# A change to a kernel

A Trainium2 kernel in raw Bass. Each change is traced through the code before it is run; then its result is given, and at the end why.

## The inputs

From the reference program:

~~~python
D_MODEL = 1024
BATCH = 1
SEQ = 256
DEPTH = 2
GRID_W = 64
NA_HEADS = 8
NA_HEAD_DIM = 64
NA_WIDTH = NA_HEADS * NA_HEAD_DIM
NA_KR_MAX = 8
NA_KW = 16
HY_WIDTH = 512
HY_SHORT = 3
HY_POS_BANDS = 16
HY_POS_DIM = 1 + 2 * HY_POS_BANDS
HY_FFN_HIDDEN = 64
HY_DECAY_TARGET = 1e-2
HY_FAST_PCT = 0.3
HY_SLOW_PCT = 1.5
HY_FILTER_SCALE = 0.03
N_BRANCHES = 2
IN_WIDTH = 3 * NA_WIDTH + 3 * HY_WIDTH + N_BRANCHES * D_MODEL
PEER_HEADS = 8
PEER_NKEYS = 128
PEER_N = PEER_NKEYS * PEER_NKEYS
PEER_DKEY = 256
PEER_TOPK = 16
PEER_CHUNK = 128
EPS = 1e-6
kernel_name = "hybrid_na_hyena_peer_encoder"
_drawn_inputs = setup_inputs
def setup_inputs(seed: int = 0) -> dict:
    key = jax.random.key(seed)
    ks = iter(jax.random.split(key, 32))
    def nrm(shape, scale):
        return jax.random.normal(next(ks), shape, jnp.float32) * scale
    return {
        "x": nrm((BATCH, SEQ, D_MODEL), 1.0),
        "norm1_g": 1.0 + nrm((DEPTH, D_MODEL), 0.02),
        "w_in": nrm((DEPTH, D_MODEL, IN_WIDTH), D_MODEL ** -0.5),
        "gate_b": nrm((DEPTH, N_BRANCHES, D_MODEL), 0.02),
        "na_q_g": 1.0 + nrm((DEPTH, NA_HEAD_DIM), 0.02),
        "na_k_g": 1.0 + nrm((DEPTH, NA_HEAD_DIM), 0.02),
        "na_rpb": nrm((DEPTH, NA_HEADS, 2 * NA_KR_MAX - 1, 2 * NA_KW - 1), 0.02),
        "hy_conv_w": nrm((DEPTH, HY_SHORT, 3 * HY_WIDTH), HY_SHORT ** -0.5),
        "hy_conv_b": nrm((DEPTH, 3 * HY_WIDTH), 0.02),
        "hy_w1": nrm((DEPTH, HY_POS_DIM, HY_FFN_HIDDEN), HY_POS_DIM ** -0.5),
        "hy_b1": nrm((DEPTH, HY_FFN_HIDDEN), 0.02),
        "hy_freq": 1.0 + nrm((DEPTH, HY_FFN_HIDDEN), 0.02),
        "hy_w2": nrm((DEPTH, HY_FFN_HIDDEN, HY_FFN_HIDDEN), HY_FFN_HIDDEN ** -0.5),
        "hy_b2": nrm((DEPTH, HY_FFN_HIDDEN), 0.02),
        "hy_w3": nrm((DEPTH, HY_FFN_HIDDEN, 2 * HY_WIDTH), HY_FILTER_SCALE * HY_FFN_HIDDEN ** -0.5),
        "hy_bias": nrm((DEPTH, HY_WIDTH), 1.0),
        "w_up_na": nrm((DEPTH, NA_WIDTH, D_MODEL), NA_WIDTH ** -0.5),
        "w_up_hy": nrm((DEPTH, HY_WIDTH, D_MODEL), HY_WIDTH ** -0.5),
        "w_out": nrm((DEPTH, D_MODEL, D_MODEL), D_MODEL ** -0.5),
        "norm2_g": 1.0 + nrm((DEPTH, D_MODEL), 0.02),
        "peer_wq": nrm((DEPTH, D_MODEL, PEER_HEADS * PEER_DKEY), D_MODEL ** -0.5),
        "peer_subkeys": nrm((DEPTH, PEER_HEADS, 2, PEER_NKEYS, PEER_DKEY // 2), (PEER_DKEY // 2) ** -0.5),
        "peer_u": nrm((DEPTH, PEER_N, D_MODEL), D_MODEL ** -0.5),
        "peer_v": nrm((DEPTH, PEER_N, D_MODEL), D_MODEL ** -0.5),
    }
def setup_inputs(seed=0):
    import zlib
    import numpy as np
    out = dict(_drawn_inputs(seed))
    spreads = {}
    factors = {'gate_b': 8.0,
     'na_q_g': 8.0,
     'na_k_g': 8.0,
     'na_rpb': 8.0,
     'hy_b1': 8.0,
     'hy_freq': 8.0,
     'hy_b2': 8.0,
     'norm2_g': 8.0,
     'peer_wq': 2.918,
     'peer_subkeys': 2.918,
     'peer_u': 3.248,
     'peer_v': 2.905}
    for name, (base, spread) in spreads.items():
        noise = np.random.default_rng([zlib.crc32(name.encode()), seed]).standard_normal(out[name].shape)
        drawn = base * np.exp(spread * noise) if base else spread * noise
        out[name] = __import__('jax').numpy.asarray(drawn.astype(out[name].dtype))
    for name, factor in factors.items():
        out[name] = (out[name] * factor).astype(out[name].dtype)
    return out
~~~

## The kernel

This version passes the check below. Parts that the changes do not touch are left out, as marked.

~~~python
import math
from contextlib import ExitStack
import numpy as np
import concourse.bass as bass
from concourse import mybir
from concourse.alu_op_type import AluOpType as ALU
P = 128
D = 1024
S = 256
DEPTH = 2
GRID_W = 64
ROWS = S // GRID_W
NH = 8
# ... lines 14 to 20 left out
PH = 8
NK = 128
TOPK = 16
EPS = 1e-6
KT = D // P
TT = S // P
RING = 4
HT = D // 2
T_QK, T_V, T_HY, T_GATE = 0, 8, 12, 24
T_UP, T_OUT, T_WQ, T_U = 40, 48, 56, 72
T_VT = T_U + NK
TILES = T_VT + NK
GROUPS = TILES // RING
AHEAD = 2
SORTED = 52
ROUTED = 60
TOK = 4
PAIRS = TOK // 2
TGROUPS = S // TOK
LATE = NK - ROUTED
C_G1, C_G2, C_GB, C_QG, C_KG, C_CW, C_CB = 0, 8, 16, 32, 33, 34, 70
N_COLS = 82
# ... lines 43 to 45 left out
U32 = mybir.dt.uint32
# ... lines 47 to 56 left out
        self.sem, self.per_layer = sem, per_layer
    def at(self, layer, count):
        return layer * self.per_layer + count
def encoder_kernel(nc, x_in, stream, subkeys, cols, ffn_cols, w1_in, w2_in, w3_in, skip_in, rpb_in,
                   pos_in, dft_in, decay_in, spread_in, mask_in, mats_in, iota_in, out):
    ctx = ExitStack()
    with ctx:
        def sb(name, shape, dt=F32):
            return ctx.enter_context(nc.sbuf_tensor(name, shape, dt))
        def sem(name):
# ... lines 67 to 72 stand in the diff
        act_hi = sb("act_hi", [P, KT, S], F32R)
        act_lo = sb("act_lo", [P, KT, S], F32R)
        w_hi = sb("w_hi", [P, 2 * AHEAD, HT], F32R)
        w_lo = sb("w_lo", [P, 2 * AHEAD, HT], F32R)
        e_hi = sb("e_hi", [P, AHEAD, S], F32R)
        e_lo = sb("e_lo", [P, AHEAD, S], F32R)
        mats = sb("mats", [P, 3, P])
        iota = sb("iota", [P, P])
# ... lines 81 to 87 stand in the diff
        soft = sb("soft", [P, 2, 3, TT])
        slotT = sb("slotT", [P, 5, S], BF16)
# ... lines 90 to 94 left out
        bank = [ctx.enter_context(nc.psum_tensor(f"bank{i}", [P, 512], F32)) for i in range(8)]
        identity, mean_all, by_head = mats[:, 0, :], mats[:, 1, :], mats[:, 2, :]
        experts = arena[:, :].rearrange("p (j t) -> p j t", t=S)
        def part(kb, *dims, dt=F32):
            n = int(np.prod(dims))
            v = arena[:, int(kb * 256):int(kb * 256) + n]
            if dt != F32:
                v = v.bitcast(dt)
            names = "abcd"[:len(dims)]
            if len(dims) > 1:
# ... lines 105 to 112 stand in the diff
        zT = part(8, 4, S)
# ... lines 114 to 119 left out
        u_pad = part(36, 12, S + 2)
# ... lines 121 to 129 left out
        bias = part(77, NH, TT, S)
# ... lines 131 to 136 stand in the diff
        decay = part(113, TT, HW)
# ... lines 138 to 142 left out
        q2T = part(24, 2 * PH, S)
# ... lines 144 to 151 left out
        top_i = part(121, 2 * PH, TOPK, dt=U32)
        top_if = part(122, PH, 2, TOPK)
        best_s = part(123, PH * TOPK)
        best_i = part(123.5, PH, TOPK, dt=U32)
        rank = part(124, 2, PH * TOPK, dt=U32)
        rank_f = part(125, 2, PH * TOPK)
# ... lines 158 to 167 stand in the diff
        tables_in = sig("tables_in", 16 * (2 + ROWS))
        subk_in = sig("subk_in", 16)
        ring_full = [sig(f"ring_full{s}", 16 * GROUPS) for s in range(RING)]
        hi_ready = sig("hi_ready", 2 * TILES)
        lo_ready = [sig(f"lo_ready{half}", TILES) for half in range(2)]
        tile_done = sig("tile_done", TILES)
        e_hi_ready = sig("e_hi_ready", NK)
        e_lo_ready = sig("e_lo_ready", NK)
# ... lines 176 to 182 stand in the diff
        h_hi_ready = sig("h_hi_ready", KT)
        h_ready = sig("h_ready", KT)
# ... lines 185 to 193 stand in the diff
        qk_ready = sig("qk_ready", 4)
# ... lines 195 to 217 left out
        out_used = sig("out_used", 8)
        score_done = sig("score_done", 8)
        score_copied = sig("score_copied", 8)
# ... lines 221 to 225 left out
        route_done = sig("route_done", 1)
# ... lines 227 to 238 left out
        stored = sem("stored")
        block = ctx.enter_context(nc.Block())
        @block.sync
        def _(sp):
# ... lines 243 to 278 left out
            for b in range(KT // 2):
                two = slice(2 * b, 2 * b + 2)
                sp.dma_start(xT[:, two, :], x_in[:, two, :]).then_inc(x_loaded[b], 16)
            for slot in range(RING):
                load(slot, slot)
            with sp.Fori(0, DEPTH - 1) as l:
                layer_loads(l)
# ... lines 286 to 294 stand in the diff
                part_ = 2 * (tile % AHEAD) + half
                eng.tensor_tensor(w_lo[:, part_, :], ring[:, tile % RING, half * HT:(half + 1) * HT],
                                  w_hi[:, part_, :].bitcast(F32), ALU.subtract).then_inc(lo_ready[half].sem, 1)
        @block.gpsimd
        def _(pool):
            with pool.Fori(0, DEPTH) as l:
                with pool.Fori(0, POOL_TILES // RING) as i:
                    pool.wait_ge(layer_chain, l + 1)
# ... lines 303 to 318 left out
                for n in range(NK - RING, NK - AHEAD):
                    v_low(0, n)
# ... lines 321 to 338 stand in the diff
                    n = n_split[0]
                    n_split[0] += 1
                    high_parts(l, 0, n)
                act.drain()
                act.sem_clear(act_chain)
                def link(ins):
                    steps[0] += 1
                    ins.then_inc(act_chain, 1)
                    act.wait_ge(act_chain, steps[0])
                def root(tmp, src, n, done):
                    nc.scalar.activation(tmp[0:n, 0, :], src, ACT.Sqrt, bias=eps_col[0:n, :]).then_inc(done, 1)
                def load_table(function):
                    nc.scalar.activation(table_dummy[:, :], eps_col[:, :], function)
                def tile_wait(tile):
                    assert n_split[0] == tile + AHEAD
                    split_next()
# ... lines 355 to 393 stand in the diff
                tile_wait(T_V + 3)
                for tt in range(TT):
                    nc.scalar.activation(v_tok[:, tt, :], bank[6 + tt][:, :], ACT.Copy).then_inc(v_ready.sem, 1)
# ... lines 397 to 420 left out
                for h in range(NH):
                    gate(2 * h)
                    act.wait_ge(pT_done.sem, pT_done.at(l, h + 1))
                    nc.scalar.activation(probs_T[:, h % 2, :, :], bank[6][:, :].rearrange(
                        "p (k q) -> p k q", k=TT), ACT.Copy).then_inc(pT_ready.sem, 1)
# ... lines 426 to 428 left out
                for tt in range(TT):
                    act.wait_ge(zt_done.sem, zt_done.at(l, tt + 1))
                    nc.scalar.activation(z_tok[:, tt, :], bank[4 + tt][:, :], ACT.Copy).then_inc(zt_ready.sem, 1)
# ... lines 432 to 452 stand in the diff
                    nc.scalar.activation(s_all[:, tt, g * 512:(g + 1) * 512], bank[4 + g][:, :], ACT.Copy
                                         ).then_inc(score_copied.sem, 1)
# ... lines 455 to 461 left out
                def expert_high(i, n):
                    nc.scalar.activation(e_hi[:, n % AHEAD, :], experts[:, bass.ds(i * RING + n, 1), :].rearrange(
                        "p a t -> p (a t)"), ACT.Copy).then_inc(e_hi_ready.sem, 1)
# ... lines 465 to 501 left out
                for half in range(2):
                    if half:
                        act.wait_ge(tile_done.sem, tile_done.at(l, TILES))
# ... lines 505 to 508 left out
        @block.vector
# ... lines 510 to 523 stand in the diff
                def link(ins):
                    count[0] += 1
                    ins.then_inc(dve_chain, 1)
                    dve.wait_ge(dve_chain, count[0])
                def refine(tmp, src, n):
                    y0, t, y = tmp[0:n, 1, :], tmp[0:n, 0, :], tmp[0:n, 2, :]
                    link(V.reciprocal(y0, tmp[0:n, 0, :]))
# ... lines 531 to 551 stand in the diff
                                           ALU.subtract)
                def sine_argument(n, b):
# ... lines 554 to 559 left out
                    link(V.scalar_tensor_tensor(arg[f, :], turns[f, :], -TWO_PI_HI, arg[f, :], ALU.mult, ALU.add))
# ... lines 561 to 572 stand in the diff
                V.tensor_tensor(w3_sd[f, 1, :], w3[f, 0, :], w3[f, 1, :], ALU.subtract
                                ).then_inc(w3_ready.sem, 1)
                def normalise_qk(n):
                    dve.wait_ge(spread_done.sem, spread_done.at(l, n + 1))
                    gain = C_QG if n < 2 else C_KG
                    V.scalar_tensor_tensor(qk_n[:, 2 * n:2 * n + 2, :].rearrange("p a t -> p (a t)"),
                                           qk_raw[:, 2 * n:2 * n + 2, :].rearrange("p a t -> p (a t)"),
# ... lines 580 to 587 stand in the diff
                    normalise_qk(n)
# ... lines 589 to 691 left out
                dve.wait_ge(tile_done.sem, tile_done.at(l, T_OUT))
# ... lines 693 to 696 left out
                for m in range(8):
# ... lines 698 to 704 stand in the diff
                    dve.sem_clear(route_chain)
                    def step(ins):
                        taken[0] += 1
                        ins.then_inc(route_chain, 1)
                        dve.wait_ge(route_chain, taken[0])
                    dve.wait_ge(score_copied.sem, tt * 4 + score_copied.at(l, 4))
                    step(V.tensor_copy(s_cur[:, :, :].rearrange("p a b -> p (a b)"),
                                       s_all[:, bass.ds(tt, 1), :].rearrange("p a b -> p (a b)")))
                    for m in range(2 * PH):
# ... lines 714 to 716 left out
                        step(V.max(top_s[:, m, 8:16], s_rest[:, m, :]))
# ... lines 718 to 725 stand in the diff
                        step(V.max(b0, c))
# ... lines 727 to 731 left out
                    V.tensor_scalar(rank[:, 0, :], flat_i, 4, None, ALU.logical_shift_right)
# ... lines 733 to 746 stand in the diff
                expd_v = expd[:, :, :].rearrange("p t (h k) -> p (t h) k", k=TOPK)
# ... lines 748 to 762 left out
                for tt in range(TT):
# ... lines 764 to 769 left out
                    link(V.tensor_tensor(w_rest[:, :], w_rest[:, :], slotT[:, 3, cols_], ALU.subtract))
# ... lines 771 to 784 stand in the diff
                                    ).then_inc(onehot_chain, 1)
# ... lines 786 to 788 left out
                    wide = [P, 3, NK, 2]
# ... lines 790 to 796 stand in the diff
                    if n:
# ... lines 798 to 800 left out
                    V.tensor_tensor(w, w, bank[2 + n % 2][:, :].rearrange("p (t j) -> p j t", t=TOK),
                                    ALU.mult).then_inc(g_used.sem, 1)
                def store_late(i, n):
                    dve.wait_ge(gelu_done.sem, gelu_done.at(l, i * RING + (ROUTED + n + 1)))
                    w = experts[:, bass.ds(i * RING + (ROUTED + n), 1), :].rearrange("p a t -> p (a t)")
                    V.tensor_tensor(w, w, fresh[n % 2], ALU.mult).then_inc(late_stored.sem, 1)
# ... lines 807 to 837 left out
                with dve.Fori(0, NK // RING - 1) as i:
                    for s in range(RING):
                        low_parts(V, l, i, T_VT + s + AHEAD, [0])
# ... lines 841 to 846 stand in the diff
                    else:
                        dve.wait_ge(v_sum.sem, v_sum.at(l, 1))
                    V.tensor_copy(v_out[:, 2 * half + 1, :], bank[5 + 2 * half][:, :]).then_inc(sum_by_dve.sem, 1)
                for b in range(4):
                    dve.wait_ge(delta_done.sem, delta_done.at(l, b + 1))
                    V.tensor_tensor(xT[:, 2 * b:2 * b + 2, :].rearrange("p a t -> p (a t)"), delta[b][:, :],
                                          xT[:, 2 * b:2 * b + 2, :].rearrange("p a t -> p (a t)"), ALU.add
                                    ).then_inc(trunk_in.sem, 1)
        @block.tensor
        def _(pe):
            T = nc.tensor
            with pe.Fori(0, DEPTH) as l:
                def parts_ready(i, tile, half):
# ... lines 860 to 908 stand in the diff
                    if n == 1:
                        pe.wait_ge(tile_copied.sem, tile_copied.at(l, 8))
# ... lines 911 to 913 left out
                        ins.then_inc(ss_done.sem, 1)
# ... lines 915 to 920 stand in the diff
                        for tt in range(TT):
# ... lines 922 to 928 left out
                    ins.then_inc(tile_done.sem, 1)
# ... lines 930 to 1005 left out
                def up(n, wait=None):
                    for j in (0, 1):
# ... lines 1008 to 1013 left out
                        for k in range(4):
                            if wait is not None:
                                wait(k)
                            first = 4 * (n // 4)
# ... lines 1018 to 1042 left out
                for k0 in (0, 4):
                    for m in range(2):
# ... lines 1045 to 1049 left out
                        if k0:
                            ins.then_inc(tile_done.sem, 1)
                for m in range(2, 8):
# ... lines 1053 to 1074 stand in the diff
                        m = 4 * g + c
                        ins = T.matmul(bank[4 + g][:, c * P:(c + 1) * P], q2T[:, m, tt * P:(tt + 1) * P],
                                       subk[:, m, :], start=True, stop=True)
                    ins.then_inc(score_done.sem, 1)
                def u_tile(i, s, first):
                    if first + s >= 2:
                        pe.wait_ge(gelu_done.sem, gelu_done.at(l, i * RING + (first + s - 1)))
                    contract(bank[s % 2][:, 0:S], i, T_U + first + s).then_inc(tile_done.sem, 1)
# ... lines 1083 to 1089 left out
                def v_tile(i, n):
                    first, last = i is None and n == 0, n == NK - 1
# ... lines 1092 to 1094 left out
                    for half in range(2):
# ... lines 1096 to 1099 left out
                        for tt in range(TT):
                            tokens = slice(tt * P, (tt + 1) * P)
                            for w_, e_ in ((w_hi, e_hi), (w_lo, e_hi), (w_hi, e_lo)):
                                ins = T.matmul(bank[4 + 2 * half + tt][:, :], e_[:, n % AHEAD, tokens], w_[:, part_, :],
                                               start=first and w_ is w_hi and e_ is e_hi, stop=last and e_ is e_lo,
                                               skip_group_check=True)
# ... lines 1106 to 1111 stand in the diff
                    for s in range(RING):
# ... lines 1113 to 1152 left out
    lo, hi = math.log(1e-2) / 1.5, math.log(1e-2) / 0.3
# ... lines 1154 to 1156 left out
    ahead = np.stack([np.cos(theta), -np.sin(theta)])
# ... lines 1158 to 1163 left out
    heads = np.zeros((P, KT, 2 * NH))
    for m in range(KT):
        for half in range(2):
            heads[half * HD:(half + 1) * HD, m, 2 * m + half] = 1.0
    mats = np.stack([np.eye(P), np.full((P, P), 1.0 / D), heads.reshape(P, P) / HD], axis=1).astype(f32)
    iota = np.tile(np.arange(P, dtype=f32), (P, 1))
# ... lines 1170 to 1198 left out
    cols = np.concatenate([
        column(a["norm1_g"]), column(a["norm2_g"]), column(gate_b),
        np.tile(a["na_q_g"], (1, 2))[:, :, None], np.tile(a["na_k_g"], (1, 2))[:, :, None],
        taps, column(a["hy_conv_b"])], axis=2)
# ... lines 1203 to 1224 left out
~~~

## The check

Each version is built for the chip and then run in the instruction-level simulator with its race detector on. The run must end, and the outputs must be finite and agree with the reference within bounds. A version can fail by a data race, a semaphore race, a deadlock, NaN or inf, wrong values, a read of memory that it has not written, or a refusal by the build. The simulator fills memory that was never written with NaN and refuses most reads of bytes that still belong to an earlier tile.

## Change 1, to the kernel above

~~~diff
--- before.py
+++ after.py
@@ -67,6 +67,7 @@
             return ctx.enter_context(nc.semaphore(name))
         def sig(name, per_layer):
             return Signal(sem(name), per_layer)
+        arena_at = nc.sbuf_base
         arena = sb("arena", [P, NK * S])
         ring = sb("ring", [P, RING, D])
         xT = sb("xT", [P, KT, S])
@@ -81,7 +82,7 @@
         iota_k = sb("iota_k", [P, TOPK])
         eps_col = sb("eps_col", [P, 1])
         iota_t = sb("iota_t", [P, NK, 2], BF16)
-        all_cols = sb("all_cols", [P, DEPTH, N_COLS])
+        all_cols = sb("all_cols", [P, DEPTH + 1, N_COLS])
         col = sb("col", [P, N_COLS])
         half_gate_b = sb("half_gate_b", [P, 16])
         norm_tmp = sb("norm_tmp", [P, 3, S])
@@ -105,8 +106,11 @@
                 sizes = {c: d for c, d in zip(names[1:], dims[1:])}
                 v = v.rearrange(f"p ({' '.join(names)}) -> p {' '.join(names)}", **sizes)
             return v
-        squares = part(0, KT, S)
         hT = part(0, KT, S)
+        def rounded(name, kb):
+            return nc.alloc_sbuf_tensor_at(name, [P, KT, S], F32R, offset=arena_at + kb * 1024)
+        raw_hi = [None, rounded("raw_hi1", 49), rounded("raw_hi2", 8)]
+        raw_lo = [None, rounded("raw_lo1", 24), rounded("raw_lo2", 16)]
         spectrum = part(0, 2, TT, HW)
         merged = part(24, KT, S)
         qk_raw = part(8, 8, S)
@@ -131,6 +135,7 @@
         scores = part(93, 2, TT, S)
         probs = part(97, 2, TT, S)
         qk_tmp = part(93, 3, S)
+        qk_var = part(96, S)
         spread = part(97, KT, P)
         probs_T = part(101, 2, TT, S)
         dft = part(105, 4, TT, S)
@@ -158,10 +163,16 @@
         best_all = part(126, TT, PH * TOPK)
         expd = part(127, TT, PH * TOPK)
         slots = norm_tmp[:, :, :].rearrange("p a b -> p (a b)").rearrange("p (t c s) -> p t c s", t=TT, c=3)
+        keys_ps = bank[4][:, 0:NK]
+        iota_ps = bank[4][:, NK:NK + TOPK]
+        index_ps = bank[4][:, S:2 * S].rearrange("p (h s k) -> p h s k", s=2, k=TOPK)
+        second_ps = bank[5][:, 0:PH * TOPK].rearrange("p (h k) -> p h k", k=TOPK)
+        weight_ps = bank[5][:, 0:3 * P]
         v_out = part(8, 4, 512)
         delta = [bank[0], bank[1], bank[2], bank[4]]
         fresh = [bank[6 + n][:, 0:S] for n in range(2)]
-        consts_in = sem("consts_in")
+        cols_in = sem("cols_in")
+        iota_in_sbuf = sem("iota_in_sbuf")
         mats_loaded = sem("mats_loaded")
         x_loaded = [sem(f"x_loaded{b}") for b in range(KT // 2)]
         net_in = sig("net_in", 16 * 8)
@@ -176,7 +187,11 @@
         trunk_in = sig("trunk_in", KT // 2)
         layer_chain = sem("layer_chain")
         setup_done = sig("setup_done", 1)
-        sq_ready = sig("sq_ready", KT)
+        raw_hi_ready = sig("raw_hi_ready", 2 * KT)
+        raw_ready = sig("raw_ready", 2 * KT)
+        sq_ready = sig("sq_ready", KT // 2 + KT)
+        sq_used = sig("sq_used", KT // 2 + KT)
+        sum_ready = sig("sum_ready", 2)
         ms_done = sig("ms_done", 2)
         root_ready = sig("root_ready", 2)
         h_made = sig("h_made", KT)
@@ -185,9 +200,11 @@
         ffn_done = sig("ffn_done", 2)
         arg_ready = sig("arg_ready", 2)
         sin_done = sig("sin_done", 2)
-        tile_copied = sig("tile_copied", 52)
+        tile_copied = sig("tile_copied", 36)
+        q2_ready = sig("q2_ready", 2 * PH)
         v_ready = sig("v_ready", 2)
         ss_done = sig("ss_done", 1)
+        qk_var_ready = sig("qk_var_ready", 1)
         qk_root = sig("qk_root", 1)
         qk_scale_ready = sig("qk_scale_ready", 1)
         spread_done = sig("spread_done", 4)
@@ -286,9 +303,11 @@
                 for slot in range(RING):
                     refill((l + 1) * GROUPS, slot)
             layer_loads(DEPTH - 1)
-            sp.wait_ge(trunk_in.sem, trunk_in.at(DEPTH, KT // 2))
-            sp.dma_start(out, xT[:, :, :]).then_inc(stored, 16)
-            sp.wait_ge(stored, 16)
+            for b in range(KT // 2):
+                two = slice(2 * b, 2 * b + 2)
+                sp.wait_ge(trunk_in.sem, trunk_in.at(DEPTH, b + 1))
+                sp.dma_start(out[:, two, :], xT[:, two, :]).then_inc(stored, 16)
+            sp.wait_ge(stored, 16 * (KT // 2))
         def low_parts(eng, l, i, tile, halves=(0, 1)):
             for half in halves:
                 eng.wait_ge(hi_ready.sem, hi_ready.at(l, i * (2 * RING) + (2 * tile + half + 1)))
@@ -321,18 +340,22 @@
         @block.scalar
         def _(act):
             steps = [0]
-            def high_parts(l, i, tile):
+            def high_wait(l, i, tile):
                 slot = ring_full[tile % RING]
                 act.wait_ge(slot.sem, slot.at(l, i * 16 + 16 * (tile // RING + 1)))
                 if tile >= AHEAD:
                     act.wait_ge(tile_done.sem, tile_done.at(l, i * RING + (tile + 1 - AHEAD)))
+            def high_half(tile, half):
+                nc.scalar.activation(w_hi[:, 2 * (tile % AHEAD) + half, :],
+                                     ring[:, tile % RING, half * HT:(half + 1) * HT], ACT.Copy
+                                     ).then_inc(hi_ready.sem, 1)
+            def high_parts(l, i, tile):
+                high_wait(l, i, tile)
                 for half in range(2):
-                    nc.scalar.activation(w_hi[:, 2 * (tile % AHEAD) + half, :],
-                                         ring[:, tile % RING, half * HT:(half + 1) * HT], ACT.Copy
-                                         ).then_inc(hi_ready.sem, 1)
+                    high_half(tile, half)
+            act.dma_start(all_cols[:, 0:DEPTH, :], cols).then_inc(cols_in, 16)
+            act.dma_start(iota[:, :], iota_in).then_inc(iota_in_sbuf, 16)
             act.dma_start(mats[:, :, :], mats_in).then_inc(mats_loaded, 16)
-            act.dma_start(all_cols[:, :, :], cols).then_inc(consts_in, 16)
-            act.dma_start(iota[:, :], iota_in).then_inc(consts_in, 16)
             with act.Fori(0, DEPTH) as l:
                 n_split = [0]
                 def split_next():
@@ -355,39 +378,58 @@
                 def copy_tile(tile, m, dst):
                     tile_wait(tile)
                     nc.scalar.activation(dst, bank[m % 4][:, 0:S], ACT.Copy).then_inc(tile_copied.sem, 1)
-                def square(n, b):
-                    two = slice(2 * b, 2 * b + 2)
-                    nc.scalar.activation(squares[:, two, :], xT[:, two, :], ACT.Square).then_inc(sq_ready.sem, 1)
+                def raw_high(n, k):
+                    gain = (C_G1, C_G2)[n - 1]
+                    nc.scalar.activation(raw_hi[n][:, k, :], xT[:, k, :], ACT.Copy,
+                                         scale=col[:, gain + k:gain + k + 1]).then_inc(raw_hi_ready.sem, 1)
+                def square_pair(b):
+                    if b >= 2:
+                        act.wait_ge(sq_used.sem, sq_used.at(l, b - 1))
+                    nc.scalar.activation(bank[6 + b % 2][:, :], xT[:, 2 * b:2 * b + 2, :].rearrange(
+                        "p a t -> p (a t)"), ACT.Square).then_inc(sq_ready.sem, 1)
+                def square_one(m):
+                    if m >= 2:
+                        act.wait_ge(sq_used.sem, sq_used.at(l, KT // 2 + m - 1))
+                    nc.scalar.activation(bank[2 + m % 2][:, 0:S], xT[:, m, :], ACT.Square).then_inc(sq_ready.sem, 1)
                 def norm_root(n):
                     load_table(ACT.Sqrt)
                     act.wait_ge(ms_done.sem, ms_done.at(l, n))
-                    root(norm_tmp, bank[3][:, 0:S], P, root_ready.sem)
-                def norm_high(n):
-                    for b in range(KT // 2):
+                    root(norm_tmp, bank[4][:, 0:S], P, root_ready.sem)
+                def norm_high(n, pairs):
+                    for b in pairs:
                         act.wait_ge(h_made.sem, h_made.at(l, (n - 1) * (KT // 2) + b + 1))
                         nc.scalar.activation(act_hi[:, 2 * b:2 * b + 2, :], hT[:, 2 * b:2 * b + 2, :], ACT.Copy
                                              ).then_inc(h_hi_ready.sem, 1)
+                high_wait(l, 0, 0)
+                high_half(0, 0)
+                act.wait_ge(setup_done.sem, setup_done.at(l, 1))
                 for b in range(KT // 2):
                     act.wait_ge(trunk_in.sem, trunk_in.at(l, b + 1))
-                    square(1, b)
-                split_next()
-                act.wait_ge(setup_done.sem, setup_done.at(l, 1))
-                norm_root(1)
-                split_next()
-                norm_high(1)
+                    raw_high(1, 2 * b)
+                    raw_high(1, 2 * b + 1)
+                    if b == 0:
+                        high_half(0, 1)
+                high_parts(l, 0, 1)
+                n_split[0] = AHEAD
+                for b in range(KT // 2):
+                    square_pair(b)
                 for m in range(8):
                     tile_wait(T_QK + m)
                     nc.scalar.activation(qk_raw[:, m, :], bank[m % 4][:, 0:S], ACT.Copy)
                     nc.scalar.activation(qk_sq[:, m, :], bank[m % 4][:, 0:S], ACT.Square
                                          ).then_inc(tile_copied.sem, 1)
+                    if m == 1:
+                        norm_root(1)
+                    if m in (4, 5):
+                        norm_high(1, (2 * m - 8, 2 * m - 7))
                 def hyena_in(n):
                     copy_tile(T_HY + n, 8 + n, u_pad[:, n, 1:S + 1])
                 def sine(n, dst):
                     act.wait_ge(arg_ready.sem, arg_ready.at(l, n))
                     nc.scalar.activation(dst[0:FFN, :], arg[0:FFN, :], ACT.Sin).then_inc(sin_done.sem, 1)
                 tile_wait(T_V)
-                act.wait_ge(ss_done.sem, ss_done.at(l, 1))
-                root(qk_tmp, bank[4][0:2 * NH, 0:S], 2 * NH, qk_root.sem)
+                act.wait_ge(qk_var_ready.sem, qk_var_ready.at(l, 1))
+                root(qk_tmp, qk_var[0:2 * NH, :], 2 * NH, qk_root.sem)
                 tile_wait(T_V + 1)
                 sine(1, h1)
                 tile_wait(T_V + 2)
@@ -432,21 +474,24 @@
                 for n in range(T_UP, T_OUT):
                     tile_wait(n)
                 for m in range(8):
-                    if m < 7:
-                        tile_wait(T_OUT + m)
-                    if m % 2:
-                        act.wait_ge(out_used.sem, out_used.at(l, m + 1))
-                        square(2, m // 2)
-                tile_wait(T_OUT + 7)
+                    ahead = T_OUT + m + AHEAD
+                    high_wait(l, 0, ahead)
+                    high_half(ahead, 0)
+                    act.wait_ge(out_used.sem, out_used.at(l, m + 1))
+                    raw_high(2, m)
+                    high_half(ahead, 1)
+                    square_one(m)
                 act.dma_start(subk[:, :, :], subkeys[bass.ds(l, 1)].rearrange("a p m n -> (a p) m n")
                               ).then_inc(subk_in.sem, 16)
-                norm_root(2)
-                norm_high(2)
-                with act.Fori(0, (T_U - T_WQ) // RING) as w:
+                for s in range(RING):
+                    high_parts(l, 0, T_WQ + s + AHEAD)
+                    if s == 0:
+                        norm_root(2)
+                    if s >= 2:
+                        norm_high(2, (2 * s - 4, 2 * s - 3))
+                with act.Fori(1, (T_U - T_WQ) // RING) as w:
                     for s in range(RING):
                         high_parts(l, w, T_WQ + s + AHEAD)
-                        nc.scalar.activation(q2T[:, bass.ds(w * RING + s, 1), :].rearrange("p a t -> p (a t)"),
-                                             bank[s % 4][:, 0:S], ACT.Copy).then_inc(tile_copied.sem, 1)
                 for n in range(8):
                     tt, g = n // 4, n % 4
                     act.wait_ge(score_done.sem, score_done.at(l, n + 1))
@@ -510,14 +555,22 @@
         def _(dve):
             count = [0]
             V = nc.vector
+            def setup(layer):
+                V.tensor_copy(col[:, :], all_cols[:, bass.ds(layer, 1), :].rearrange("p a n -> p (a n)"))
+                V.tensor_scalar(half_gate_b[:, :], all_cols[:, bass.ds(layer, 1), C_GB:C_GB + 16].rearrange(
+                    "p a n -> p (a n)"), 0.5, None, ALU.mult)
+                V.drain().then_inc(setup_done.sem, 1)
             V.memset(eps_col[:, :], EPS)
+            V.memset(all_cols[:, DEPTH, :], 0.0)
+            dve.wait_ge(cols_in, 16)
+            setup(0)
+            dve.wait_ge(iota_in_sbuf, 16)
+            V.tensor_copy(iota_k[:, :], iota[:, 0:TOPK])
+            V.tensor_copy(iota_t[:, :, :], iota[:, :].unsqueeze(2).to_broadcast([P, NK, 2]))
+            V.drain().then_inc(layer_chain, 1)
             for b in range(KT // 2):
                 dve.wait_ge(x_loaded[b], 16)
                 V.drain().then_inc(trunk_in.sem, 1)
-            dve.wait_ge(consts_in, 32)
-            V.tensor_copy(iota_k[:, :], iota[:, 0:TOPK])
-            V.tensor_copy(iota_t[:, :, :], iota[:, :].unsqueeze(2).to_broadcast([P, NK, 2]))
-            V.drain().then_inc(layer_chain, 1)
             with dve.Fori(0, DEPTH) as l:
                 dve.drain()
                 dve.sem_clear(dve_chain)
@@ -531,21 +584,34 @@
                     link(V.scalar_tensor_tensor(t, y0, -0.5, y0, ALU.mult, ALU.mult))
                     link(V.scalar_tensor_tensor(t, src, EPS, t, ALU.add, ALU.mult))
                     return V.scalar_tensor_tensor(y, t, 1.5, y0, ALU.add, ALU.mult)
-                def norm(n, gain):
+                def raw_low(n, k):
+                    gain = (C_G1, C_G2)[n - 1]
+                    dve.wait_ge(raw_hi_ready.sem, raw_hi_ready.at(l, (n - 1) * KT + k + 1))
+                    V.scalar_tensor_tensor(raw_lo[n][:, k, :], xT[:, k, :], col[:, gain + k:gain + k + 1],
+                                           raw_hi[n][:, k, :].bitcast(F32), ALU.mult, ALU.subtract
+                                           ).then_inc(raw_ready.sem, 1)
+                def add_squares(nr, total, squares):
+                    dve.wait_ge(sq_ready.sem, sq_ready.at(l, nr + 1))
+                    if nr in (0, KT // 2):
+                        ins = V.tensor_copy(total, squares)
+                    else:
+                        dve.wait_ge(sq_used.sem, sq_used.at(l, nr))
+                        ins = V.tensor_tensor(total, total, squares, ALU.add)
+                    ins.then_inc(sq_used.sem, 1)
+                def inverse_rms(n):
                     dve.wait_ge(root_ready.sem, root_ready.at(l, n))
-                    link(refine(norm_tmp, bank[3][:, 0:S], P))
-                    first = (n - 1) * (KT // 2)
-                    for b in range(KT // 2 + 1):
-                        if b < KT // 2:
-                            for k in (2 * b, 2 * b + 1):
-                                ins = V.scalar_tensor_tensor(hT[:, k, :], xT[:, k, :], col[:, gain + k:gain + k + 1],
-                                                             norm_tmp[:, 2, :], ALU.mult, ALU.mult)
-                            ins.then_inc(h_made.sem, 1)
-                        if b:
-                            dve.wait_ge(h_hi_ready.sem, h_hi_ready.at(l, first + b))
-                            two = slice(2 * b - 2, 2 * b)
-                            V.tensor_tensor(act_lo[:, two, :], hT[:, two, :], act_hi[:, two, :].bitcast(F32),
-                                            ALU.subtract).then_inc(h_ready.sem, 1)
+                    link(refine(norm_tmp, bank[4][:, 0:S], P))
+                def make_h(n, b):
+                    gain = (C_G1, C_G2)[n - 1]
+                    for k in (2 * b, 2 * b + 1):
+                        ins = V.scalar_tensor_tensor(hT[:, k, :], xT[:, k, :], col[:, gain + k:gain + k + 1],
+                                                     norm_tmp[:, 2, :], ALU.mult, ALU.mult)
+                    ins.then_inc(h_made.sem, 1)
+                def h_low(n, b):
+                    dve.wait_ge(h_hi_ready.sem, h_hi_ready.at(l, (n - 1) * (KT // 2) + b + 1))
+                    two = slice(2 * b, 2 * b + 2)
+                    V.tensor_tensor(act_lo[:, two, :], hT[:, two, :], act_hi[:, two, :].bitcast(F32),
+                                    ALU.subtract).then_inc(h_ready.sem, 1)
                 def two_parts(src, k, n):
                     link(V.tensor_copy(act_hi[:, k:k + n, :], src))
                     return V.tensor_tensor(act_lo[:, k:k + n, :], src, act_hi[:, k:k + n, :].bitcast(F32),
@@ -561,12 +627,21 @@
                     link(V.scalar_tensor_tensor(arg[f, :], turns[f, :], -TWO_PI_LO, arg[f, :], ALU.mult, ALU.add))
                     V.tensor_scalar(arg[f, :], arg[f, :], PI_BELOW, -PI_BELOW, ALU.min, ALU.max
                                     ).then_inc(arg_ready.sem, 1)
-                V.tensor_copy(col[:, :], all_cols[:, bass.ds(l, 1), :].rearrange("p a n -> p (a n)"))
-                V.tensor_scalar(half_gate_b[:, :], all_cols[:, bass.ds(l, 1), C_GB:C_GB + 16].rearrange(
-                    "p a n -> p (a n)"), 0.5, None, ALU.mult)
+                for k in range(KT):
+                    raw_low(1, k)
+                pair_sum = norm_tmp[:, 0:2, :].rearrange("p a t -> p (a t)")
+                for b in range(KT // 2):
+                    add_squares(b, pair_sum, bank[6 + b % 2][:, :])
+                dve.wait_ge(sq_used.sem, sq_used.at(l, KT // 2))
+                V.tensor_tensor(norm_tmp[:, 1, :], norm_tmp[:, 0, :], norm_tmp[:, 1, :], ALU.add
+                                ).then_inc(sum_ready.sem, 1)
                 V.memset(u_pad[:, :, 0:1], 0.0)
-                V.memset(u_pad[:, :, S + 1:S + 2], 0.0).then_inc(setup_done.sem, 1)
-                norm(1, C_G1)
+                V.memset(u_pad[:, :, S + 1:S + 2], 0.0)
+                inverse_rms(1)
+                for b in range(KT // 2):
+                    make_h(1, b)
+                for b in range(KT // 2):
+                    h_low(1, b)
                 dve.wait_ge(net_in.sem, net_in.at(l, net_in.per_layer))
                 f = slice(0, FFN)
                 V.tensor_tensor(w3_sd[f, 0, :], w3[f, 0, :], w3[f, 1, :], ALU.add)
@@ -580,8 +655,15 @@
                                            col[:, gain:gain + 1], bank[4 + n % 2][:, :], ALU.mult, ALU.mult
                                            ).then_inc(qk_ready.sem, 1)
                 sine_argument(1, 0)
+                heads = slice(0, 2 * NH)
+                dve.wait_ge(ss_done.sem, ss_done.at(l, 1))
+                link(V.tensor_tensor(qk_var[heads, :], bank[4][heads, 0:S], norm_tmp[heads, 2, :], ALU.mult))
+                V.tensor_tensor(qk_var[heads, :], qk_var[heads, :], norm_tmp[heads, 2, :], ALU.mult
+                                ).then_inc(qk_var_ready.sem, 1)
                 dve.wait_ge(qk_root.sem, qk_root.at(l, 1))
-                refine(qk_tmp, bank[4][0:2 * NH, 0:S], 2 * NH).then_inc(qk_scale_ready.sem, 1)
+                link(refine(qk_tmp, qk_var[heads, :], 2 * NH))
+                V.tensor_tensor(qk_tmp[heads, 2, :], qk_tmp[heads, 2, :], norm_tmp[heads, 2, :], ALU.mult
+                                ).then_inc(qk_scale_ready.sem, 1)
                 dve.wait_ge(sin_done.sem, sin_done.at(l, 1))
                 sine_argument(2, 2)
                 for n in range(4):
@@ -698,7 +780,28 @@
                     dve.wait_ge(tile_done.sem, tile_done.at(l, T_OUT + m + 1))
                     V.scalar_tensor_tensor(xT[:, m, :], bank[4 + m % 4][:, 0:S], 0.5, xT[:, m, :],
                                            ALU.mult, ALU.add).then_inc(out_used.sem, 1)
-                norm(2, C_G2)
+                    raw_low(2, m)
+                    add_squares(KT // 2 + m, norm_tmp[:, 1, :], bank[2 + m % 2][:, 0:S])
+                dve.wait_ge(sq_used.sem, sq_used.at(l, KT // 2 + KT))
+                V.drain().then_inc(sum_ready.sem, 1)
+                inverse_rms(2)
+                def scale_queries(w, s):
+                    dve.wait_ge(tile_done.sem, tile_done.at(l, w * RING + (T_WQ + s + 1)))
+                    V.tensor_tensor(q2T[:, bass.ds(w * RING + s, 1), :].rearrange("p a t -> p (a t)"),
+                                    bank[s % 4][:, 0:S], norm_tmp[:, 2, :], ALU.mult).then_inc(q2_ready.sem, 1)
+                scale_queries(0, 0)
+                scale_queries(0, 1)
+                make_h(2, 0)
+                make_h(2, 1)
+                scale_queries(0, 2)
+                make_h(2, 2)
+                make_h(2, 3)
+                scale_queries(0, 3)
+                for b in range(KT // 2):
+                    h_low(2, b)
+                with dve.Fori(1, (T_U - T_WQ) // RING) as w:
+                    for s in range(RING):
+                        scale_queries(w, s)
                 taken = [0]
                 with dve.Fori(0, TT) as tt:
                     dve.drain()
@@ -718,8 +821,12 @@
                         V.max_index(top_i[:, m, 8:16], top_s[:, m, 8:16], s_rest[:, m, :])
                     sides = top_s[:, :, :].rearrange("p (h s) k -> p h s k", s=2)
                     wide = [P, PH, TOPK, TOPK]
+                    dve.wait_ge(score_copied.sem, score_copied.at(l, 8))
+                    V.tensor_copy(keys_ps, iota_t[:, :, :].rearrange("p k t -> p (k t)").bitcast(F32))
+                    V.tensor_copy(iota_ps, iota_k[:, :])
+                    step(V.tensor_copy(second_ps, sides[:, :, 1, :]))
                     step(V.tensor_tensor(cand[:, :, :, :], sides[:, :, 0, :].unsqueeze(3).to_broadcast(wide),
-                                         sides[:, :, 1, :].unsqueeze(2).to_broadcast(wide), ALU.add))
+                                         second_ps.unsqueeze(2).to_broadcast(wide), ALU.add))
                     for h in range(PH):
                         c = cand[:, h, :, :].rearrange("p a b -> p (a b)")
                         b0, b1 = best_s[:, h * TOPK:h * TOPK + 8], best_s[:, h * TOPK + 8:h * TOPK + 16]
@@ -733,14 +840,14 @@
                     step(V.tensor_scalar(rank[:, 1, :], flat_i, TOPK - 1, None, ALU.bitwise_and))
                     V.tensor_copy(rank_f[:, :, :], rank[:, :, :])
                     V.tensor_copy(best_all[:, bass.ds(tt, 1), :].rearrange("p a k -> p (a k)"), best_s[:, :])
-                    step(V.tensor_copy(top_if[:, :, :, :].rearrange("p h s k -> p (h s) k"), top_i[:, :, :]))
+                    step(V.tensor_copy(index_ps.rearrange("p h s k -> p (h s) k"), top_i[:, :, :]))
                     for side in range(2):
                         shape3 = [P, PH * TOPK, TOPK]
                         step(V.tensor_tensor(pick[:, :, :], rank_f[:, side, :].unsqueeze(2).to_broadcast(shape3),
-                                             iota_k[:, :].unsqueeze(1).to_broadcast(shape3), ALU.is_equal))
+                                             iota_ps.unsqueeze(1).to_broadcast(shape3), ALU.is_equal))
                         pick4 = pick[:, :, :].rearrange("p (h k) a -> p h k a", h=PH)
                         step(V.tensor_tensor(pick4, pick4,
-                                             top_if[:, :, side, :].unsqueeze(2).to_broadcast(wide), ALU.mult))
+                                             index_ps[:, :, side, :].unsqueeze(2).to_broadcast(wide), ALU.mult))
                         step(V.tensor_reduce(slots[:, bass.ds(tt, 1), side, :].rearrange("p a k -> p (a k)"),
                                              pick[:, :, :], AX, ALU.add))
                 best_v = best_all[:, :, :].rearrange("p t (h k) -> p (t h) k", k=TOPK)
@@ -771,14 +878,21 @@
                     ins = V.tensor_copy(slotT[:, 4, cols_], w_rest[:, :])
                     if tt == 0:
                         link(ins)
-                ins.then_inc(route_done.sem, 1)
+                link(ins)
+                link(V.tensor_scalar(weight_ps.bitcast(U32), slotT[:, 2:5, :].rearrange("p c t -> p (c t)").bitcast(U32),
+                                     0, None, ALU.bitwise_or))
+                V.drain().then_inc(route_done.sem, 1)
                 def one_hots(i, n):
                     def pair_tokens(c, a, count):
                         return slotT[:, c, bass.ds(i * (RING * TOK) + (n * TOK + 2 * a), count)]
                     def over_keys(c):
                         return pair_tokens(c, 0, TOK).rearrange("p (a t) -> p a t", t=2).unsqueeze(2).to_broadcast(
                             [P, PAIRS, NK, 2])
-                    keys = iota_t[:, :, :].unsqueeze(1).to_broadcast([P, PAIRS, NK, 2])
+                    def pair_weights(a):
+                        words = weight_ps.rearrange("p (c w) -> p c w", c=3)
+                        return words[:, :, bass.ds(i * (RING * PAIRS) + (n * PAIRS + a), 1)].bitcast(BF16)
+                    keys = keys_ps.bitcast(BF16).rearrange("p (k t) -> p k t", t=2).unsqueeze(1).to_broadcast(
+                        [P, PAIRS, NK, 2])
                     if n:
                         dve.wait_ge(onehot_ready.sem, onehot_ready.at(l, i * RING + n))
                     V.tensor_tensor(onehot_j[:, :, :, :], keys, over_keys(1), ALU.is_equal
@@ -790,7 +904,7 @@
                     for a in range(PAIRS):
                         ins = V.tensor_tensor(weighted_j[:, n % 2, a, :, :, :],
                                               onehot_j[:, a, :, :].unsqueeze(1).to_broadcast(wide),
-                                              pair_tokens(slice(2, 5), a, 2).unsqueeze(2).to_broadcast(wide), ALU.mult)
+                                              pair_weights(a).unsqueeze(2).to_broadcast(wide), ALU.mult)
                     ins.then_inc(onehot_ready.sem, 1)
                 def weight_experts(i, n):
                     dve.wait_ge(g_done.sem, g_done.at(l, i * RING + (n + 1)))
@@ -841,6 +955,7 @@
                 for n in range(TILES - RING + AHEAD, TILES):
                     low_parts(V, l, 0, n, [0])
                 V.drain().then_inc(layer_chain, 1)
+                setup(l + 1)
                 for half in range(2):
                     if half:
                         dve.wait_ge(tile_done.sem, tile_done.at(l, TILES))
@@ -860,49 +975,48 @@
                     pe.wait_ge(lo_ready[half].sem, lo_ready[half].at(l, i * RING + (tile + 1)))
                 def weights(part_, tile, k):
                     return part_[:, 2 * (tile % AHEAD) + k // 4, (k % 4) * P:(k % 4 + 1) * P]
-                def product(out_, tile, j, k, start, stop):
-                    T.matmul(out_, weights(w_hi, tile, j), act_hi[:, k, :], start=start, stop=False,
+                def product(out_, tile, j, k, start, stop, parts=(act_hi, act_lo)):
+                    hi, lo = parts
+                    T.matmul(out_, weights(w_hi, tile, j), hi[:, k, :], start=start, stop=False,
                              skip_group_check=True)
-                    T.matmul(out_, weights(w_hi, tile, j), act_lo[:, k, :], start=False, stop=False,
+                    T.matmul(out_, weights(w_hi, tile, j), lo[:, k, :], start=False, stop=False,
                              skip_group_check=True)
-                    return T.matmul(out_, weights(w_lo, tile, j), act_hi[:, k, :], start=False, stop=stop,
+                    return T.matmul(out_, weights(w_lo, tile, j), hi[:, k, :], start=False, stop=stop,
                                     skip_group_check=True)
-                def contract(out_, i, tile, wait=None):
+                def raw_parts(n):
+                    return raw_hi[n], raw_lo[n]
+                def contract(out_, i, tile, wait=None, parts=(act_hi, act_lo)):
                     for k in range(KT):
                         if k % 4 == 0:
                             parts_ready(i, tile, k // 4)
                         if wait is not None:
                             wait(k)
-                        ins = product(out_, tile, k, k, k == 0, k == KT - 1)
+                        ins = product(out_, tile, k, k, k == 0, k == KT - 1, parts)
                     return ins
                 def trunk_part(n):
                     def wait(k):
-                        if k % 2 == 0:
-                            pe.wait_ge(h_ready.sem, h_ready.at(l, (n - 1) * (KT // 2) + k // 2 + 1))
+                        pe.wait_ge(raw_ready.sem, raw_ready.at(l, (n - 1) * KT + k + 1))
                     return wait
-                def project(tile, m, wait=None):
+                def project(tile, m, wait=None, parts=(act_hi, act_lo)):
                     if m >= 4:
                         pe.wait_ge(tile_copied.sem, tile_copied.at(l, m - 3))
-                    contract(bank[m % 4][:, 0:S], 0, tile, wait=wait).then_inc(tile_done.sem, 1)
-                def mean_square(n, b):
-                    pe.wait_ge(sq_ready.sem, sq_ready.at(l, (n - 1) * (KT // 2) + b + 1))
-                    for k in (2 * b, 2 * b + 1):
-                        ins = T.matmul(bank[3][:, 0:S], mean_all, squares[:, k, :], start=(k == 0),
-                                       stop=(k == KT - 1), skip_group_check=True)
-                    if b == KT // 2 - 1:
-                        ins.then_inc(ms_done.sem, 1)
+                    contract(bank[m % 4][:, 0:S], 0, tile, wait=wait, parts=parts).then_inc(tile_done.sem, 1)
+                def mean_square(n):
+                    pe.wait_ge(sum_ready.sem, sum_ready.at(l, n))
+                    T.matmul(bank[4][:, 0:S], mean_all, norm_tmp[:, 1, :], start=True, stop=True
+                             ).then_inc(ms_done.sem, 1)
                 def spread_scale(n):
                     for m in (2 * n, 2 * n + 1):
                         ins = T.matmul(bank[4 + n % 2][:, (m % 2) * S:(m % 2 + 1) * S], spread[0:2 * NH, m, :],
                                        qk_tmp[0:2 * NH, 2, :], start=True, stop=True)
                     ins.then_inc(spread_done.sem, 1)
-                pe.wait_ge(mats_loaded, 16)
-                for b in range(KT // 2):
-                    mean_square(1, b)
                 for m in range(8):
+                    if m == 2:
+                        pe.wait_ge(mats_loaded, 16)
+                        mean_square(1)
                     if m == 7:
                         pe.wait_ge(net_in.sem, net_in.at(l, net_in.per_layer))
-                    project(T_QK + m, m, trunk_part(1) if m == 0 else None)
+                    project(T_QK + m, m, trunk_part(1) if m == 0 else None, raw_parts(1))
                 T.matmul(bank[5][0:FFN, 0:S], w1[0:POS, :], pos[0:POS, :], start=True, stop=True
                          ).then_inc(ffn_done.sem, 1)
                 for n in range(4):
@@ -915,6 +1029,7 @@
                     if n == 3:
                         pe.wait_ge(arg_ready.sem, arg_ready.at(l, 1))
                         pe.wait_ge(sin_done.sem, sin_done.at(l, 1))
+                    pe.wait_ge(h_ready.sem, h_ready.at(l, n + 1))
                     for half in range(2):
                         parts_ready(0, T_V + n, half)
                         k, part_ = 2 * n + half, 2 * (n % AHEAD) + half
@@ -1053,22 +1168,20 @@
                     if m >= 4:
                         pe.wait_ge(out_used.sem, out_used.at(l, m - 3))
                     contract(bank[4 + m % 4][:, 0:S], 0, T_OUT + m).then_inc(tile_done.sem, 1)
-                    if m in (3, 5):
-                        mean_square(2, m // 2 - 1)
-                mean_square(2, 2)
-                mean_square(2, 3)
                 for s in range(RING):
-                    contract(bank[s % 4][:, 0:S], 0, T_WQ + s, wait=trunk_part(2) if s == 0 else None
-                             ).then_inc(tile_done.sem, 1)
+                    if s == 1:
+                        mean_square(2)
+                    contract(bank[s % 4][:, 0:S], 0, T_WQ + s, wait=trunk_part(2) if s == 0 else None,
+                             parts=raw_parts(2)).then_inc(tile_done.sem, 1)
                 with pe.Fori(1, (T_U - T_WQ) // RING) as w:
                     for s in range(RING):
-                        pe.wait_ge(tile_copied.sem, tile_copied.at(l, w * RING + (36 + s - 3)))
-                        contract(bank[s % 4][:, 0:S], w, T_WQ + s).then_inc(tile_done.sem, 1)
+                        pe.wait_ge(q2_ready.sem, q2_ready.at(l, w * RING + (s - 3)))
+                        contract(bank[s % 4][:, 0:S], w, T_WQ + s, parts=raw_parts(2)).then_inc(tile_done.sem, 1)
                 pe.wait_ge(subk_in.sem, subk_in.at(l, 16))
                 for n in range(8):
                     tt, g = n // 4, n % 4
                     if n < 4:
-                        pe.wait_ge(tile_copied.sem, tile_copied.at(l, 36 + 4 * (g + 1)))
+                        pe.wait_ge(q2_ready.sem, q2_ready.at(l, 4 * (g + 1)))
                     else:
                         pe.wait_ge(score_copied.sem, score_copied.at(l, n - 3))
                     for c in range(4):
@@ -1106,6 +1219,7 @@
                         if last and half == 0:
                             ins.then_inc(v_sum.sem, 1)
                     ins.then_inc(tile_done.sem, 1)
+                pe.wait_ge(h_ready.sem, h_ready.at(l, KT))
                 for s in range(RING):
                     u_tile(0, s, 0)
                 with pe.Fori(0, SORTED // RING - 1) as i:
~~~

### Trace

1. Hunks in order.
- `arena_at` is taken before `arena`. `all_cols` grows by one row (82 words, 328 bytes).
- `squares` goes. `raw_hi`/`raw_lo` are F32R tensors placed over the arena at KB 49/24 (norm 1) and 8/16 (norm 2). `qk_var` sits at KB 96.
- PSUM views `keys_ps`, `iota_ps`, `index_ps` lie in bank 4; `second_ps`, `weight_ps` in bank 5.
- New semaphores: `cols_in`, `iota_in_sbuf`, `raw_hi_ready`, `raw_ready`, `sq_used`, `sum_ready`, `q2_ready`, `qk_var_ready`.
- The output DMA is split in four.
- ScalarE: raw parts, squares into banks 6/7 or 2/3, roots moved.
- VectorE: `setup`, `raw_low`, `add_squares`, `scale_queries`, late scaling of q/k, routing through PSUM.
- TensorE: QK and WQ contract the raw parts; one mean matmul per norm goes into bank 4.

2. Setup. `setup(0)` runs after `cols_in` 16; its drain increments `setup_done` to 1. ScalarE waits `setup_done.at(l, 1)`, which is 1 and then 2. `setup(l + 1)` ends layer 0 at 2 and layer 1 at 3. Does the last one read unwritten memory? It reads row 2, written by `V.memset(all_cols[:, DEPTH, :], 0.0)`; the DMA fills rows 0:2 only, so the two are disjoint. `eps_col` is covered by the same drain. ScalarE's last `col` reads (`raw_high(2, m)`) precede the `raw_hi_ready` counts VectorE has already waited on.

3. Placement. `part(kb)` starts at kb*256 words, the tensors at `arena_at + kb * 1024` bytes: the same bytes if the arena is the next allocation, which the line order gives. Norm 1: `raw_lo1` 24..32, `raw_hi1` 49..57, `hT` 0..8, `qk_raw` 8..16. `u_pad` has 12*258 words from 36, ending at 48.1, below 49, so its memsets miss `raw_hi1`. Norm 2: `raw_hi2` 8..16, `raw_lo2` 16..24, `hT` 0..8, `q2T` 24..40, all disjoint. Owners of part of 49..77 are in left-out lines.

4. Layer start. In layer 1, raw_high writes the arena after `trunk_in.at(1, 1)` = 5. The first delta add increments to 5, after the V sums and therefore after every expert read. VectorE `raw_low(1, 0)` waits `raw_hi_ready` 17 in layer 1, whose producer waited on that trunk increment, so its read of its own `xT` write is ordered by semaphore. TensorE k = 0 waits `raw_ready` 17, k = 7 waits 24: sixteen increments a layer, matching `2 * KT`.

5. Squares, norm 1. b=0,1 fill banks 6,7; b=2 waits `sq_used` 1, b=3 waits 2. VectorE nr=0 copies, nr=1 waits `sq_used` 1 before adding, and so on to 4; then `sq_used` 4 guards the fold into `norm_tmp[:, 1, :]`. Are banks 6/7 still being read from layer 0? Squares start after four trunk adds, and the deltas need `v_out` from both halves, so no. In layer 0 nothing earlier used them.

6. Deadlock at the first norm? TensorE projects tiles 0 and 1, then waits `sum_ready` 1. ScalarE has issued all squares before `tile_wait(T_QK)`, so VectorE reaches the sum. ScalarE at m=1 waits `ms_done`, then the root frees VectorE. At m=4,5 it makes pairs 0,1 and 2,3. TensorE needs `h_ready` only at the V tiles. The chain closes.

7. Bank 4 reuse: `ss` is written at V loop n=1, while `inverse_rms(1)` reads the mean there. n=0 already waited `h_ready.at(l, 1)`, incremented by `h_low(1, 0)` behind the linked refine. The same wait frees banks 6/7 for the V products. V tile n uses k = 2n, 2n+1 and waits n+1, which matches the pair.

8. q/k scale. `qk_var` = ss * r * r, with the first product linked. The root is of var + eps and the refined value is multiplied by r again: the right normalised scale. ScalarE waits `qk_var_ready` after `tile_wait(T_V)`; TensorE issues `ss` before V tile 1, whose high parts came from the split in `tile_wait(T_QK + 7)`. No cycle. The last refine step is linked before its in-place product.

9. T_OUT. m=0: ScalarE splits T_OUT+2 (needs tile T_OUT done), waits `out_used` 1, writes `raw_hi2[0]`, then squares into bank 2. m=2 waits `sq_used` 5, VectorE's nr=4. m=7: splits T_WQ+1, the same final split as before. Could `up` still hold banks 2/3? Tile T_OUT's second half needs all merged parts, so `up` has been consumed. VectorE ends at `sq_used` 12, then the drain gives `sum_ready` 2.

10. WQ. s=0 writes bank 0, and `mean_square(2)` before s=1 waits `sum_ready`, so banks 2/3 are free by s=2. The means in bank 4 follow every `out_used`. ScalarE supplies tiles T_WQ+2 before `norm_root(2)`. VectorE scales tile 0, then 1, makes h pairs 0 and 1, scales 2, makes pairs 2 and 3, then scales 3. TensorE w=1, s=0 waits `q2_ready` 1 for bank 0; w=3, s=3 waits 12 for tile 11, in the same bank 3. `q2_ready` totals 16, and scores wait 4, 8, 12, 16. `act_hi` is rewritten only after `ms_done`, behind all T_OUT reads; U tiles wait `h_ready` 8.

11. Routing views. Bank 4: 0..128 keys, 128..144 iota, 256..512 index (8*2*16 = 256): disjoint. Bank 5: `second_ps` 128 words, later `weight_ps` 384. VectorE waits `score_copied.at(l, 8)` before writing, so score reads are over. PSUM inputs: cand has one, each pick step one, `is_equal` one (keys), the weighted product one. The Trainium skill's PSUM page says a second PSUM tensor input reads as zeros; none occurs. Its 4-byte write rule holds too, since keys go in as F32 words and weights as U32; bf16 is only read.

12. Is the word indexing right? Token 16i + 4n + 2a, halved, is 8i + 2n + a, equal to `i * (RING * PAIRS) + (n * PAIRS + a)`. Plane stride is 128 words in both. The fp32 copy of paired bf16 integers 0..127 meets no NaN and no nonzero subnormal. The slotT writes are linked before `weight_ps` is formed, and the drain precedes `route_done`.

13. Do banks 4/5 survive until the last one-hot? U tiles use 0/1, g uses 2/3, `fresh` 6/7. The V sums in 4..7 need weighted experts, later than all one-hots. The bank that receives the transposed slots is in left-out lines, so that overlap cannot be checked.

14. Output: waits are `trunk_in` 9..12, with 4 initial plus 8 increments; the final wait is 64 over four DMAs. This closes. The SBUF total cannot be formed, and the growth is 328 bytes.

15. Weighing. No printed line gives a fault. The riskiest new access is the long-lived `keys_ps`/`weight_ps` in banks 4/5, closed at the front by `dve.wait_ge(score_copied.sem, score_copied.at(l, 8))`. The remaining doubt lies in the unseen transpose bank and the unseen owners of KB 49..57. The forecast is a pass.

Verdict before the run: it passes the check (chance of passing: 83 in 100).

### Result

The version was refused by the build.

~~~text
AssertionError: SBUF tensor raw_hi1_49 offset=66657 not aligned to 32
  line 1335, in kernel: encoder_kernel(nc, out=out, **aps)
  line 112, in encoder_kernel: raw_hi = [None, rounded("raw_hi1", 49), rounded("raw_hi2", 8)]
  line 111, in rounded: return nc.alloc_sbuf_tensor_at(name, [P, KT, S], F32R, offset=arena_at + kb * 1024)
~~~

## Trying a fix

The build refuses the first placed tensor, `raw_hi1`: its offset 66657 is not a multiple of 32. `rounded` computes `arena_at + kb * 1024`, and 49 * 1024 is 50176, so `arena_at` is 16481, which is 32 * 515 + 1. The added line `arena_at = nc.sbuf_base` sets this off: it takes the raw allocation base before `arena` is placed. Step 3 took that base for the start of the arena, yet a tensor with a start aligned to 32 would begin at 16512. Each kb * 1024 is a multiple of 32, so all four placements inherit the odd byte. A repair must supply the aligned start. Rounding `arena_at` up once mends all four; rounding inside `rounded` would give the same offsets but leave `arena_at` wrong. That `arena` itself starts at 16512 is likely, not printed.

~~~diff
--- before.py
+++ after.py
@@ -68,5 +68,5 @@
         def sig(name, per_layer):
             return Signal(sem(name), per_layer)
-        arena_at = nc.sbuf_base
+        arena_at = (nc.sbuf_base + 31) // 32 * 32
         arena = sb("arena", [P, NK * S])
         ring = sb("ring", [P, RING, D])
~~~

`arena_at` becomes 16512 and `raw_hi1` lands at 66688, which is 2084 * 32; the other three offsets are multiples of 32 too. No semaphore count and no allocation size changes. The risk is that the allocator places `arena` elsewhere, which would shift the four tensors against the `part` views. The rest of the large change is also still unrun: the SBUF total, the owners of KB 49..57 and the transpose bank stay unseen. A pass is the likelier outcome. Chance of passing: 76 in 100.

The patched version passed the check.

The run confirms that the build accepts all four placements and that the whole change passes the simulator; it was not on a chip. Rounding `arena_at` cures the address fault for the check. It adds no order, gives up no part of the change, and mends `raw_hi` and `raw_lo` together. The run printed no address, so the start of `arena` at 16512 remains an inference. No other hunk was tested alone.

## Why change 1 failed

The rule that decides the case comes from the build: a tensor placed at an explicit SBUF offset has to start on an aligned address, here a multiple of 32 bytes. The Trainium skill's SBUF page asks that an operand start at a multiple of its element size, and an odd address breaks that too for 4-byte elements. Before the change the printed views of the arena were cut from the tensor `arena`, so the allocator chose the start and no printed line formed an address.

On a chip. The build refuses this version, so no program exists and nothing reaches a chip.

The trace in hindsight. Step 3 went wrong. It wrote "the same bytes if the arena is the next allocation, which the line order gives". Line order shows that `arena` is allocated next; it does not show that `nc.sbuf_base` is already aligned, nor that no padding goes before `arena`. The step compared kilobyte ranges relative to the base and never formed an absolute address. Asking what remainder the base may have would have exposed the risk, although its value can be worked out only from the offset in the message.

Step 15 named `keys_ps`/`weight_ps` as the riskiest access and left the explicit placement out of its doubts, apart from the owners of KB 49..57. Its forecast of a pass was wrong for the version as written. The patched version passed, so the check found no fault in the placements, the new semaphore counts or the routing through PSUM that steps 3 to 14 went through.

To carry over. When a change places a tensor at an explicit SBUF offset taken from the allocator's current pointer, form the absolute address and check its alignment (32 bytes here). Also check that the pointer equals the start of the buffer it is meant to overlay once that buffer has been aligned.
